# A change to a kernel

A Trainium2 kernel in raw Bass. Each change is traced through the code before it is run; then its result is given, and at the end why.

## The inputs

From the reference program:

~~~python
D_MODEL = 1024
BATCH = 1
SEQ = 256
DEPTH = 2
GRID_W = 64
CTX_LEN = 256
HEAD_DIM = 64
ATTN_SCALE = HEAD_DIM ** -0.5
CONV_A_CH = D_MODEL // 2
CONV_A_WIDTH = 31
CONV_B_CH = D_MODEL // 2
CONV_B_WIDTH = 3
CONV_SPLITS = [CONV_A_CH, 2 * CONV_A_CH, 2 * CONV_A_CH + CONV_B_CH, 2 * CONV_A_CH + 2 * CONV_B_CH]
CONV_IN_COLS = 2 * CONV_A_CH + 3 * CONV_B_CH
CONV_OUT_ROWS = CONV_A_CH + CONV_B_CH
GQA_Q_HEADS = (D_MODEL // 2) // HEAD_DIM
GQA_KV_HEADS = GQA_Q_HEADS // 4
NA_HEADS = (D_MODEL // 2) // HEAD_DIM
NA_WIN_ROWS = 8
NA_WIN_COLS = 16
Q_BLOCK = 128
ROPE_THETA = 10000.0
ROPE_AXIS_DIM = HEAD_DIM // 2
Q_COLS_C = GQA_Q_HEADS * HEAD_DIM
KV_COLS_C = GQA_KV_HEADS * HEAD_DIM
COLS_D = NA_HEADS * HEAD_DIM
ATTN_SPLITS = [Q_COLS_C, Q_COLS_C + KV_COLS_C, Q_COLS_C + 2 * KV_COLS_C,
               Q_COLS_C + 2 * KV_COLS_C + COLS_D, Q_COLS_C + 2 * KV_COLS_C + 2 * COLS_D]
ATTN_IN_COLS = Q_COLS_C + 2 * KV_COLS_C + 3 * COLS_D
N_GROUPS = 4
DEPTH_2 = 1
def setup_inputs(seed=0):
    out = dict(first_inputs(seed))
    for name, value in second_inputs(seed + 1).items():
        if name != "x":
            out[name + "_2"] = value
    return out
def setup_inputs(seed=0):
    import zlib
    import numpy as np
    out = dict(_drawn_inputs(seed))
    spreads = {}
    factors = {'ctx': 5.836,
     'ada_b': 4.859,
     'conv_a_dw_b': 8.0,
     'conv_a_ln_g': 8.0,
     'conv_a_ln_b': 8.0,
     'q_norm_g': 8.0,
     'k_norm_g': 8.0,
     'na_rel_bias': 8.0,
     'router_b1': 8.0,
     'router_b2': 8.0,
     'b_mod_2': 5.639,
     'norm1_g_2': 6.861,
     'ssm_a_re_2': 64.0,
     'ssm_a_im_2': 64.0,
     'ssm_log_dt_2': 64.0,
     'ssm_b_re_2': 64.0,
     'ssm_b_im_2': 64.0,
     'ssm_c_re_2': 64.0,
     'ssm_c_im_2': 64.0,
     'b_ssm_glu_2': 47.168,
     'kv_norm_g_2': 8.0,
     'idx_k_norm_g_2': 8.0,
     'norm2_g_2': 3.901}
    for name, (base, spread) in spreads.items():
        noise = np.random.default_rng([zlib.crc32(name.encode()), seed]).standard_normal(out[name].shape)
        drawn = base * np.exp(spread * noise) if base else spread * noise
        out[name] = jnp.asarray(drawn.astype(out[name].dtype))
    for name, factor in factors.items():
        out[name] = (out[name] * factor).astype(out[name].dtype)
    return out
~~~

## The kernel

This version passes the check below. Parts that the changes do not touch are left out, as marked.

~~~python
from contextlib import ExitStack
import numpy as np
import concourse.bass as bass
from concourse import mybir
ALU = mybir.AluOpType
ACT = mybir.ActivationFunctionType
F32 = mybir.dt.float32
F32R = mybir.dt.float32r
I32 = mybir.dt.int32
AX = mybir.AxisListType.X
P = 128
D = 1024
KD = D // P
SEQ = 256
TOK = 2 * SEQ
# ... lines 16 to 20 left out
CAP = 32
MOST = NE + 2 * TOK // CAP
RING = 6
SLOT = 4096
FFN = 2816
KF = FFN // P
PIECES = 36
EARLY = 4
EARLY_SUMMED = (4, 5, 6)
# ... lines 30 to 36 left out
TAPS = 31
# ... lines 38 to 48 left out
GELU_C = float(np.sqrt(2.0 / np.pi))
PARAM = dict(cond=16, cond2=8, ada_b0=48, ada_b1=48, b_mod=48, ln1_g=16, ln1_b=16, ln2_g=16, ln2_b=16,
# ... lines 51 to 53 left out
CONST = dict(ident=128, before=128, iota=SEQ, cos=64, sin=64, window=64, causal=512, rev=32, rev4=4, parity=2)
def places(widths):
    at, out = 0, {}
    for name, width in widths.items():
        out[name] = (at, width)
        at += width
    return out, at
PARAM_AT, PARAM_W = places(PARAM)
# ... lines 62 to 64 left out
        self.sem, self.n = sem, 0
# ... lines 66 to 68 left out
def weight_chunks(w):
    def rows(ap, c0, c1, k0=0, k1=None):
        v = ap.rearrange("(k p) n -> p k n", p=P)
        return v[:, k0:(k1 or v.shape[1]), c0:c1]
    def cols(ap, edges):
        return [rows(ap, a, b) for a, b in zip(edges, edges[1:])]
# ... lines 75 to 81 stand in the diff
    part = cols(w["attn_w_in"][0], [0, 512, 768, 1280, 1792, 2304])
    attn = iter([part[2]] + part[:2] + part[3:] + cols(w["attn_w_out"][0], [0, 512, 1024]))
    middle = [next(attn) if p is None else pieces[p] for p in MIDDLE]
    w_in = cols(w["w_in_2"][0], [0, 512, 1024, 1476, 1988, 2500, 3012, 3524])
    nothing = [None] * 2
    after = nothing + pieces[28:31] + w_in[:1] + nothing + w_in[1:5] + nothing + w_in[5:] + pieces[31:35]
    after += cols(w["w_ssm_glu_2"][0], [0, 1024, 2048])
    after += cols(w["w_attn_proj_2"][0], [0, 1024]) + pieces[35:] + cols(w["w_out_2"][0], [0, 512, 1024])
    edges = list(range(0, FFN, 512)) + [FFN]
    for a, b in zip(edges, edges[1:]):
        after += [rows(w["w_ffn_gate_2"][0], a, b), rows(w["w_ffn_up_2"][0], a, b)]
    after += [rows(w["w_ffn_down_2"][0], 0, D, k, min(k + 4, KF)) for k in range(0, KF, 4)]
    return before, middle, after
def two_blocks(nc, w, out):
    before, middle, after = weight_chunks(w)
    per_moe = 3 * NE
    start = {"before": 0, "moe0": len(before), "middle": len(before) + per_moe}
    start["moe1"] = start["middle"] + len(middle)
    start["after"] = start["moe1"] + per_moe
    with ExitStack() as ctx:
# ... lines 102 to 105 left out
        def rounded(name, of, first, width):
            return nc.alloc_sbuf_tensor_at(name, [P, width], F32R, offset=where[of] + 4 * first)
        where, widths = {}, {}
        sems = {}
        def sem(name):
            if name not in sems:
                sems[name] = ctx.enter_context(nc.semaphore(name))
            return sems[name]
# ... lines 114 to 124 left out
        mods = sb("mods", 96 + 96 + 48)
# ... lines 126 to 130 left out
        V_BANKS, A_BANKS = bank[:4], bank[4:]
        def v3(t, off, a, b):
            return t[:, off:off + a * b].rearrange("p (a b) -> p a b", a=a)
        def v4(t, off, a, b, c):
            return t[:, off:off + a * b * c].rearrange("p (a b c) -> p a b c", a=a, b=b)
        def pr(name, i=0, n=None):
            a, width = PARAM_AT[name]
            return par[:, a + i:a + (width if n is None else i + n)]
# ... lines 139 to 141 left out
        X = v3(x_t, 0, KD, TOK)
        H = v3(h_t, 0, KD, TOK)
# ... lines 144 to 146 left out
        MOD = [v3(mods, 0, 48, 2), v3(mods, 96, 48, 2), v3(mods, 192, 48, 1)]
        def mod(i, part, k, src):
            return MOD[i][:, part * 8 + k, src:src + 1]
        def chunk(n, k, cols):
            return v3(ring, (n % RING) * SLOT, k, cols)
        v_full, v_free, a_full, a_free = sem("v_full"), sem("v_free"), sem("a_full"), sem("a_free")
        slot_loaded = [sem(f"slot_loaded{i}") for i in range(RING)]
        marks = {}
        read_by = {}
        def conv_chunk(j):
# ... lines 157 to 163 stand in the diff
                return conv_chunk(5) + 2 + p - 12
            if p < 28:
                return start["middle"] + MIDDLE.index(p)
            return start["after"] + (2 + p - 28 if p < 31 else 16 + p - 31 + 3 * (p == 35))
        cond_pad, cond2_pad = v3(sm, 72, KD, 32), v3(par, PARAM_AT["c_im"][0], KD, 32)
        cond_kept = v3(par, PARAM_AT["rw"][0], KD, 32)
        def piece_rows(p):
            if p in (21, 22, 23):
                return b3[:, 5632 + P * (p - 21):5760 + P * (p - 21)]
            at = 5504 + P * (p // 2 if p < EARLY else p % 2) if p < 12 else (3584 + P * (p % 4) if p >= 28 else P * (p % 6))
            return b3[:, at:at + P]
        tok_in = v3(b12, 0, 4, D)
# ... lines 176 to 179 left out
        ya_pad, cb_pad = v4(b3, 0, 4, 2, PW), v4(b3, 4 * 2 * PW, 4, 2, QW)
# ... lines 181 to 184 left out
        acc = H
        h_tok = v3(b12, 0, 4, D)
# ... lines 187 to 198 left out
        slot_id, lane = b3[:, 5812:5813], sm[:, 26:27]
        n_chunks, key, later = [b3[:, 3616 + 40 * i:3649 + 40 * i] for i in range(3)]
        ahead, here, product, base_diag = [b3[:, 3744 + 32 * i:3776 + 32 * i] for i in range(4)]
# ... lines 202 to 251 left out
        def _(pe):
            lane = {"v": 0, "a": 0}
            def group(which, emit, b=None):
                n = lane[which]
                full, free, banks = (v_full, v_free, V_BANKS) if which == "v" else (a_full, a_free, A_BANKS)
                if n >= 4:
                    pe.wait_ge(free, n - 3)
                emit(banks[n % 4]).then_inc(full, 1)
                lane[which] = n + 1
            def taken():
                pe.wait_ge(v_free, lane["v"])
                if lane["a"]:
                    pe.wait_ge(a_free, lane["a"])
            left_out = [start["after"] + j for j, c in enumerate(after) if c is None]
            def loaded(n):
                loads = n // RING + 1 - sum(m < n and m % RING == n % RING for m in left_out)
                pe.wait_ge(slot_loaded[n % RING], 16 * loads)
            def done_with(n):
                read_by[n] = (lane["v"], lane["a"])
            def mark(name):
                marks[name] = (lane["v"], lane["a"])
            def sum_k(o, lhs, rhs, nk, parts=()):
                for k in range(nk):
                    for event, count in parts(k) if parts else ():
                        pe.wait_ge(sem(event), count)
                    last = pe.matmul(o, lhs(k), rhs(k), start=(k == 0), stop=(k == nk - 1))
                return last
            def channel_out(n, lanes, rhs, nk, ncols, ntok, parts=()):
                loaded(n)
                wt = chunk(n, nk, ncols)
# ... lines 282 to 286 left out
            def token_out(n, which, lhs, tiles, ncols, parts=()):
                loaded(n)
                wt = chunk(n, KD, ncols)
# ... lines 290 to 303 left out
            def to_four_banks(src, ntok):
                pe.wait_ge(v_free, lane["v"])
                spread_four(V_BANKS, src, ntok // 4, v_full)
                lane["v"] += 4
            def norm_sum(name, event, ones, parts):
                def emit(b):
                    for k, part in enumerate(parts):
                        pe.wait_ge(sem(f"{name}_{event}"), k + 1)
# ... lines 312 to 328 left out
            def transposes(b, pieces):
                for o, i in pieces:
                    last = pe.transpose(b[0:i.shape[-1], o:o + i.shape[0]], i, ident[0:i.shape[0], 0:i.shape[0]])
                return last
            def turn_state_weights(j):
                group("a", lambda b: transposes(b, [(P * i, s5w(4 * j + i)) for i in range(4)]))
            def moe(layer, tiles, pieces=((), (), ())):
                n0 = start[f"moe{layer}"]
                ntok = tiles * P
                half = ntok // 2
                def logits(b):
                    rw = par[:, PARAM_AT["rw"][0] + 288 * layer:]
                    for k in range(KD):
                        for event, count in made_by(2 * layer, k):
                            pe.wait_ge(sem(event), count)
# ... lines 344 to 353 left out
                pe.wait_ge(v_free, lane["v"])
                group("v", lambda b: transposes(b, [(P * c, logit_t[:, c * P:(c + 1) * P]) for c in range(tiles // 2)]))
                for i in range(2 * tiles):
                    t, half = i // 2, i % 2
# ... lines 358 to 377 left out
                            pe.matmul(v3(b, NE, tiles - 1, NE), cn("before"), sel[:, 1:tiles, :], start=False, stop=False)
# ... lines 379 to 422 left out
                pe.wait_ge(a_free, lane["a"])
                rows = value_rows.rearrange("p t n -> p (t n)")
# ... lines 425 to 428 left out
                def combine(n, half):
# ... lines 430 to 432 left out
                    pe.wait_ge(s["part_added"], n * KD + 4 * half + 8)
# ... lines 434 to 443 left out
                with pe.Fori(0, NE // 2) as pair:
                    for j in range(2):
                        e = pair * 2 + j
                        cs = [n0 + 3 * j + i for i in range(3)]
                        wg, wu, wd = chunk(cs[0], KD, HID), chunk(cs[1], KD, HID), chunk(cs[2], 4, D)
                        lower, upper = (bound[0], bound[1]) if j == 0 else (bound[1], bound[2])
                        with pe.Fori(lower, upper):
                            n = pe.snap(chunk_no)
                            pe.reg_add(chunk_no, chunk_no, 1)
                            def expert_loaded(i):
                                pe.wait_ge(slot_loaded[cs[i] % RING], pair * 16 + 16 * (cs[i] // RING + 1))
# ... lines 455 to 474 left out
                                pe.reg_load(bound[1], cum[0:1, bass.ds(e + 2, 1)])
                            expert_loaded(2)
                            pe.wait_ge(s["hid_ready"], n + 1)
                            pe.wait_ge(s["y_taken"], n + 1)
                            four_lanes(bank[2], hid_t.rearrange("p (k s) -> p k s", k=4), wd, 4, 256).then_inc(s["y_full"], 1)
# ... lines 480 to 491 stand in the diff
                loaded(n)
                wt = chunk(n, KD, 512)
                c = cond_pad if p < 21 else cond_kept if p < 24 else cond2_pad
                def emit(b):
                    for k in range(KD):
                        for j in range(4):
                            last = pe.matmul(b[32 * j:32 * j + 32, 0:P], c[:, k, :], wt[:, k, j * P:(j + 1) * P],
                                             start=(k == 0), stop=(k == KD - 1), tile_position=(0, 32 * j))
                    return last
                group("a", emit)
                done_with(n)
                mark(f"piece{p}")
            def turn_piece(p):
                pe.wait_ge(a_free, marks[f"piece{p}"][1])
                group("a", lambda b: transposes(b, [(0, piece_rows(p))]))
            def turn_pieces(ps):
                for p in ps:
                    pe.wait_ge(a_free, marks[f"piece{p}"][1])
                group("a", lambda b: transposes(b, [(P * i, piece_rows(p)) for i, p in enumerate(ps)]))
            def piece_step(p):
# ... lines 512 to 546 stand in the diff
                pe.wait_ge(sem("early_summed"), 2 * i + 2)
                def emit(b):
                    for j in range(4):
                        for src in range(2):
                            last = pe.matmul(b[:, 2 * j + src:2 * j + src + 1], wt[src][:, j * P:(j + 1) * P],
                                             ones_c[:, 0:1], start=True, stop=True)
                    return last
                group("v", emit)
                done_with(n)
            p = EARLY + len(EARLY_SUMMED)
            for j, which in enumerate("vaava"):
                n = conv_chunk(j)
                loaded(n)
                wt = chunk(n, KD, 512)
                for m in range(4):
                    if j:
# ... lines 563 to 569 stand in the diff
                    if j == 1 and m in (0, 2, 3):
                        early_sum((0, 2, 3).index(m))
                    if (j, m) in ((1, 3), (2, 1), (2, 3), (3, 1), (3, 3)):
                        piece_step(p)
                        p += 1
            turn_piece(11)
            mark("pieces")
            n = conv_chunk(5)
# ... lines 578 to 583 left out
            wt = chunk(n, KD, 512)
            pe.wait_ge(a_free, lane["a"])
            for m in range(4):
                for k in range(4, KD):
                    pe.matmul(A_BANKS[(lane["a"] + m) % 4][:, :], wt[:, k, m * P:(m + 1) * P], conv_y[:, k, :],
# ... lines 589 to 591 left out
            for m in range(4):
                def first_branch(b):
                    for k in range(4):
                        if m == 0:
                            pe.wait_ge(sem("conv_ya"), k + 1)
                        last = pe.matmul(b[:, :], wt[:, k, m * P:(m + 1) * P], conv_y[:, k, :], start=False, stop=(k == 3))
                    return last
                group("a", first_branch)
            done_with(n)
            channel_out(n + 1, "a", lambda k: conv_y[:, k, :], KD, 512, TOK)
            mark("y_conv")
# ... lines 603 to 670 left out
            for u in range(18):
# ... lines 672 to 675 left out
                if u == 2:
                    pe.wait_ge(a_free, lane["a"])
# ... lines 678 to 703 left out
            pe.wait_ge(a_free, lane["a"])
            mark("states_in")
            channel_out(n, "a", lambda k: U[:, k, :], KD, 512, SEQ, lambda k: [("u1_ready", k + 1)])
            pe.wait_ge(a_free, lane["a"])
# ... lines 708 to 760 left out
            def glu(j, m):
                if m == 0:
                    loaded(n + 20 + j)
                wt = chunk(n + 20 + j, 4, 1024)
# ... lines 765 to 780 left out
            def latent_score(u):
                h, t = u // 2, u % 2
                pe.wait_ge(v_free, marks[f"latent_query{h}"][0])
# ... lines 784 to 795 left out
            def latent_out(h):
                p0 = HD * (h % 2)
                pe.wait_ge(v_free, marks[f"mix{2 * h + 1}"][0])
# ... lines 799 to 828 left out
            pe.wait_ge(a_free, lane["a"])
# ... lines 830 to 835 left out
            for j in range(6):
                cols = min(512, FFN - 512 * j)
# ... lines 838 to 857 left out
            for c in range(4):
                wt = down_chunk(c)
# ... lines 860 to 878 left out
        def _(dv):
            step = Count(sem("dve_step"))
            taken = Count(v_free)
            def done():
                if step.n:
                    dv.wait_ge(step.sem, step.n)
                if taken.n:
                    dv.wait_ge(v_free, taken.n)
            def full():
                dv.wait_ge(v_full, taken.n + 1)
                return V_BANKS[taken.n % 4]
            def do(ins):
                step(ins)
                done()
# ... lines 893 to 905 left out
            def modulate(i, part, event, source=None, ks=range(KD)):
                for k in ks:
                    if source:
                        dv.wait_ge(sem(source), k + 1)
                    ins = dv.tensor_scalar(H[:, k, 0:SEQ], X[:, k, 0:SEQ], mod(i, part + 1, k, 0), mod(i, part, k, 0),
                                           ALU.mult, ALU.add)
                    ins.then_inc(sem(event), 1)
# ... lines 913 to 919 left out
            def modulate_scaled(norm, i, part, event, ks):
                for k in ks:
                    if k < KD - 1:
                        dv.wait_ge(sem(f"ln{norm}_scaled"), k + 2)
                    else:
                        dv.wait_ge(v_free, taken.n)
                    dv.tensor_scalar(H[:, k, 0:SEQ], X[:, k, 0:SEQ], mod(i, part + 1, k, 0), mod(i, part, k, 0),
                                     ALU.mult, ALU.add).then_inc(sem(event), 1)
# ... lines 928 to 932 left out
            def four_taken(ins):
                taken.n += 4
                return ins.then_inc(v_free, 4)
# ... lines 936 to 949 left out
            def moe(layer, tiles, prepare=None):
# ... lines 951 to 1006 left out
                if layer == 0:
# ... lines 1008 to 1037 left out
                    dv.sem_inc(v_free, 3)
# ... lines 1039 to 1059 left out
                own, both = picks[:, :, 0:tiles], v4(picked, 0, 2, tiles, CAP)
# ... lines 1061 to 1064 left out
                def place_tokens(n):
                    dv.wait_ge(s["picked"], n * 2 + 1)
                    tt(both, cn("iota", 0, CAP).unsqueeze(1).unsqueeze(1).broadcast_to([P, 2, tiles, CAP]),
                       own.unsqueeze(3).broadcast_to([P, 2, tiles, CAP]), ALU.is_equal).then_inc(s["picked"], 1)
# ... lines 1069 to 1080 left out
                def add_parts(n, half):
                    for j in range(4):
                        dv.wait_ge(s["part_full"], n * KD + 4 * half + j + 1)
                        a_ = acc[:, 2 * j + half, 0:ntok]
# ... lines 1085 to 1104 left out
            def residual(i, y, ntok, source, first):
                ready = Count(sem(f"ln{i}_ready"))
                for k in range(KD):
                    dv.wait_ge(source, first + k + 1)
                    ready(dv.scalar_tensor_tensor(X[:, k, 0:ntok], X[:, k, 0:ntok], ALPHA, y[:, k, 0:ntok],
                                                  ALU.mult, ALU.add))
            def block_norm(i, ntok):
                centre_and_scale(f"ln{i}", X[:, :, 0:ntok], KD, ntok)
            dv.memset(ones_d[:, :], 1.0 / D).then_inc(sem("ones"), 1)
            dv.memset(ones_m[:, :], 1.0 / 512).then_inc(sem("ones"), 1)
            dv.memset(ones_c[:, :], 1.0).then_inc(sem("ones"), 1)
            dv.memset(eps["ln"], LN_EPS).then_inc(sem("ones"), 1)
            dv.memset(eps["rms"], RMS_EPS).then_inc(sem("ones"), 1)
            step(dv.memset(cond_pad, 0.0))
# ... lines 1119 to 1141 stand in the diff
                dv.wait_ge(slot_loaded[n % RING], 16 * (n // RING + 1))
                second = second_sum[i]
                for k in range(KD):
                    for src, o in ((1, second), (0, wt[:, 0, :])):
                        c = cond_s[:, k, src:src + 1]
                        if k == 0:
                            step(dv.tensor_scalar(o, wt[:, 0, :], c, None, ALU.mult))
                            continue
                        dv.wait_ge(step.sem, step.n - 1 + (1 - src if k == KD - 1 else 0))
                        ins = dv.scalar_tensor_tensor(o, wt[:, k, :], c, o, ALU.mult, ALU.add)
# ... lines 1152 to 1155 left out
            def take_early(i):
                b = full()
                at = 4 * EARLY_SUMMED[i]
                taken(dv.tensor_copy(MOD[0][:, at:at + 4, :], v3(b, 0, 4, 2)))
# ... lines 1160 to 1162 left out
            do(dv.tensor_reduce(lane, b12[:, 4096:4224], AX, ALU.add))
            do(dv.tensor_scalar(sm[:, 27:28], lane, 1.0 / CAP, 0.5 - 0.5 / CAP, ALU.mult, ALU.subtract))
            do(dv.tensor_scalar(sm[:, 27:28], sm[:, 27:28], ROUND, ROUND, ALU.add, ALU.subtract))
            do(dv.scalar_tensor_tensor(lane, sm[:, 27:28], -float(CAP), lane, ALU.mult, ALU.add))
            step(dv.tensor_scalar(pick[:, :], lane.broadcast_to([P, P]), 0.0, None, ALU.is_equal))
# ... lines 1168 to 1171 left out
            do(dv.tensor_scalar(order[:, NE:NE + 1], lane, 2.0, 4096.0, ALU.is_lt, ALU.mult))
            do(tt(order[:, NE:NE + 1], order[:, NE:NE + 1], lane, ALU.subtract))
            step(dv.tensor_scalar(by_rank, lane, 2.0, None, ALU.is_ge))
            step(dv.scalar_tensor_tensor(first_two, lane, 2.0, lane, ALU.is_lt, ALU.mult))
            do(dv.tensor_scalar(order[:, NE:NE + 1], order[:, NE:NE + 1], float(NE), None, ALU.add))
# ... lines 1177 to 1192 left out
            for tap in range(TAPS):
                for m in range(4):
                    o = a_val[:, m, :].rearrange("p (s n) -> p s n", s=2)
                    src = ya_pad[:, m, :, tap:tap + SEQ]
                    wt = pr("dwa", m * TAPS + tap, 1)
# ... lines 1198 to 1202 left out
                    else:
                        dv.wait_ge(step.sem, step.n - 3 + m)
                        dv.scalar_tensor_tensor(o, src, wt, o, ALU.mult, ALU.add).then_inc(sem("cln_ready"), 1)
# ... lines 1206 to 1213 left out
            for tap in range(3):
                for m in range(4):
                    o = a_sig[:, m, :].rearrange("p (s n) -> p s n", s=2)
                    src = cb_pad[:, m, :, tap:tap + SEQ]
                    wt = pr("dwb", m * 3 + tap, 1)
# ... lines 1219 to 1227 left out
            dv.wait_ge(a_free, marks["pieces"][1])
# ... lines 1229 to 1232 left out
            dv.tensor_copy(st[:, 0:1], mods[:, 0:1]).then_inc(sem("mods_ready"), 1)
# ... lines 1234 to 1244 left out
            residual(1, H, TOK, sem("y_moe0"), 0)
# ... lines 1246 to 1293 left out
            at = 0
# ... lines 1295 to 1303 left out
            dv.tensor_scalar(st[:, 0:at], st[:, 0:at], 1.0 / HD, RMS_EPS, ALU.mult, ALU.add).then_inc(sem("head_stats"), 1)
# ... lines 1305 to 1352 left out
            dv.tensor_copy(cond2_pad[:, :, 2:3], cond2_s.unsqueeze(2)).then_inc(sem("s5_expanded"), 1)
# ... lines 1354 to 1360 left out
            def stat(i, u):
                at = 64 + 8 * i + 2 * (u % 4)
# ... lines 1363 to 1430 left out
            for m in range(4):
                first = marks["states_in"][1]
                dv.wait_ge(a_full, first + m + 1)
                dv.tensor_copy(xs_t[:, m, :], A_BANKS[(first + m) % 4][:, 0:SEQ]).then_inc(a_free, 1)
            dv.wait_ge(a_free, first + 4)
            scan, gelu = Count(sem("scan_done")), Count(sem("y_gelu"))
            def run_states(i):
                z = turned[i % 2]
                cos_t, sin_t = phases[i]
                both = lambda a: a.unsqueeze(2).broadcast_to([P, 4, 2, SEQ])
# ... lines 1441 to 1476 left out
            def dsa_variances():
                sq = pr("b_im", 0, 384)
                at = [0, 128, 192, 320]
# ... lines 1480 to 1593 left out
            first = marks["y_block2"][1] - 8
            for k in range(KD):
                dv.wait_ge(a_full, first + k + 1)
# ... lines 1597 to 1603 left out
            for k in range(KD):
# ... lines 1605 to 1608 left out
                dv.tensor_scalar(U[:, k, :], X2[:, k, :], pr("final", k, 1), None, ALU.mult).then_inc(sem("x_gained"), 1)
# ... lines 1610 to 1617 left out
        def _(ac):
            taken = Count(a_free)
            def full():
                ac.wait_ge(a_full, taken.n + 1)
                return A_BANKS[taken.n % 4]
            def act(o, i, f, **kw):
                return ac.activation(o, i, f, **kw)
            def modulate(i, part, event, source=None, ks=range(KD)):
                for k in ks:
                    if source:
                        ac.wait_ge(sem(source), k + 1)
                    ins = act(H[:, k, SEQ:TOK], X[:, k, SEQ:TOK], ACT.Identity, scale=mod(i, part + 1, k, 1),
                              bias=mod(i, part, k, 1))
                    ins.then_inc(sem(event), 1)
            def square(name, z, nk, sq, source):
                for k in range(nk):
                    if source == f"{name}_centred" and k == nk - 1:
                        ac.wait_ge(v_free, marks[f"{name}_mean"][0])
# ... lines 1636 to 1646 left out
            def scaled(name, k, nk):
                if k < nk - 1:
                    ac.wait_ge(sem(f"{name}_scaled"), k + 2)
                else:
                    ac.wait_ge(v_free, marks[f"{name}_inverse"][0])
# ... lines 1652 to 1657 left out
            def modulate_scaled(norm, i, part, event):
                for k in range(KD):
                    scaled(f"ln{norm}", k, KD)
                    for src in range(2):
                        if src or k < 2:
                            cols = slice(src * SEQ, (src + 1) * SEQ)
                            ins = act(H[:, k, cols], X[:, k, cols], ACT.Identity, scale=mod(i, part + 1, k, src),
                                      bias=mod(i, part, k, src))
                    ins.then_inc(sem(event), 1)
            def shift(name, i_shift, event):
                for k in range(KD):
                    scaled(name, k, KD)
                    act(U[:, k, :], U[:, k, :], ACT.Identity, bias=mod(2, i_shift, k, 0)).then_inc(sem(event), 1)
            def given_to_vector(n):
                taken.n += n
            def gated(i, part, ntok, o):
                for m in range(KD):
                    b = full()
                    for src in range(ntok // SEQ):
                        ins = act(o[:, m, src * SEQ:(src + 1) * SEQ], b[:, src * SEQ:(src + 1) * SEQ], ACT.Copy,
                                  scale=mod(i, part, m, src))
                    taken(ins)
            def moe(layer, tiles, pieces=((), (), ())):
# ... lines 1681 to 1684 left out
                for i in range(2 * tiles):
                    b, t, half = full(), i // 2, i % 2
                    rows = h_tok[:, t, 512 * half:512 * half + 512].rearrange("p (m k q) -> p m q k", m=2, k=KD)
# ... lines 1688 to 1717 left out
                for t in range(tiles):
                    ins = act(value_rows[:, t, :], b[:, 0:P], ACT.Copy, scale=ones_m[:, t:t + 1])
                taken(ins)
                for i in range(4):
                    b = full()
                    taken(act(spread[:, i, 0:ntok], b[:, 0:ntok], ACT.Copy))
                act(y_sb, cn("iota"), ACT.Copy, scale=0.0).then_inc(s["y_taken"], 1)
                ac.wait_ge(sem(f"table_ready{layer}"), 1 if layer else 2)
                total = ac.value_load(cum[0:1, NE:NE + 1], min_val=1, max_val=MOST)
                with ac.Fori(0, total) as n:
# ... lines 1728 to 1730 left out
                    act(y_sb, bank[2][:, 0:256], ACT.Copy).then_inc(s["y_taken"], 1)
                fetch_root()
                if layer == 0:
                    ac.wait_ge(sem("moe_done0"), 1)
                    for k in range(KD):
                        for src in range(2):
                            cols = slice(src * SEQ, (src + 1) * SEQ)
                            ins = act(H[:, k, cols], acc[:, k, cols], ACT.Copy, scale=mod(0, 5, k, src))
                        ins.then_inc(sem("y_moe0"), 1)
            first = PARAM_AT["ada_b1"][0]
            ac.dma_start(par[:, 0:first], w["params"][:, 0:first]).then_inc(sem("params"), 16)
# ... lines 1742 to 1744 left out
            act(sm[:, 0:16], pr("cond"), ACT.Silu).then_inc(sem("cond_ready"), 1)
            act(cond2_s, pr("cond2"), ACT.Silu).then_inc(sem("cond_ready"), 1)
            ac.wait_ge(sem("dve_step"), 2)
            ac.wait_ge(sem("cond_ready"), 2)
            act(cond_pad[:, :, 0:2], cond_s, ACT.Copy).then_inc(sem("cond_padded"), 1)
            act(cond_pad[:, :, 2:3], cond2_s.unsqueeze(2), ACT.Copy).then_inc(sem("cond_padded"), 1)
            def take_tokens(ks):
# ... lines 1752 to 1758 stand in the diff
                b = full()
                taken(act(MOD[i][:, at:at + 4, :], v3(b, 0, 4, 32)[:, :, c:c + width], ACT.Copy))
            def take_piece(p):
                b = full()
                taken(act(piece_rows(p), b[:, 0:P], ACT.Copy))
            def piece_step(p):
# ... lines 1765 to 1781 stand in the diff
            for j, (dst, f) in enumerate(((None, None), (a_sig, ACT.Sigmoid), (c_gate, ACT.Copy), (None, None),
                                          (b_gate, ACT.Copy))):
                for m in range(4):
                    if dst is not None:
                        b = full()
                        taken(act(dst[:, m, :], b[:, :], f))
# ... lines 1788 to 1790 left out
            take_turned(11)
            ac.wait_ge(sem("consts"), 32)
            fetch_root()
            take_mean(TOK)
            square("cln", a_val, 4, cln_sq, "cln_centred")
            root("cln_", TOK)
            for m in range(4):
# ... lines 1798 to 1804 stand in the diff
            modulate_scaled(0, 0, 3, "h2_a0")
            moe(0, 4, ROUTER0)
            take_piece(18)
            take_piece(19)
            norm_stats(1, TOK, lambda: take_piece(20))
            modulate_scaled(1, 1, 0, "h_a1")
            act(dt, pr("log_dt"), ACT.Exp).then_inc(sem("dt_ready"), 1)
            for m in range(4):
                b = full()
                taken(act(qd_t[:, m, :], b[:, 0:SEQ], ACT.Copy))
            b = full()
            for i, p in enumerate(NORM1[:2]):
                ins = act(MOD[1][:, 4 * (p - 12):4 * (p - 12) + 4, :], v3(b, P * i, 4, 32)[:, :, 0:2], ACT.Copy)
            taken(ins)
            take_turned(NORM1[2])
            ac.wait_ge(sem("angle_ready"), 1)
            act(mag, ta, ACT.Exp).then_inc(sem("angle_done"), 1)
            act(sinv, turn, ACT.Sin, scale=TWO_PI).then_inc(sem("angle_done"), 1)
            act(cosv, cosv, ACT.Sin, scale=TWO_PI).then_inc(sem("angle_done"), 1)
            ac.wait_ge(sem("head_stats"), 1)
            act(st[:, 36:60], st[:, 0:24], ACT.Sqrt).then_inc(sem("head_stats"), 1)
            for m in range(4):
                b = full()
                taken(act(kd_t[:, m, :], b[:, :], ACT.Copy))
            for t in range(4):
                b = full()
                taken(act(vd_tok[:, t, :], b[:, :], ACT.Copy))
            def exponentials(u):
                for i in range(2):
# ... lines 1834 to 1839 left out
                    at = 2 * (u % 4) + i
                    act(prob[u % 3][i], bank[2 * (u % 2) + i][:, :], ACT.Exp, scale=SCALE, bias=st[:, 72 + at:73 + at],
                        accum_out=st[:, 80 + at:81 + at]).then_inc(sem("exp_done"), 1)
            exponentials(0)
            for u in range(17):
# ... lines 1845 to 1850 left out
                for i in range(2):
# ... lines 1852 to 1854 left out
                    act(prob_t[i].rearrange("p k n -> p (k n)"), bank[4 + i][:, :], ACT.Copy).then_inc(sem("pt_taken"), 1)
# ... lines 1856 to 1894 left out
            def phase(i):
                cos_t, sin_t = phases[i]
                ac.wait_ge(sem("phase_ready"), i + 1)
                act(sin_t, sin_t, ACT.Sin, scale=TWO_PI).then_inc(sem("phase_done"), 1)
                act(cos_t, cos_t, ACT.Sin, scale=TWO_PI).then_inc(sem("phase_done"), 1)
            def gelu_tanh(i):
                ac.wait_ge(sem("gelu_arg"), i + 1)
                act(gelu_t, gelu_t, ACT.Tanh, scale=GELU_C).then_inc(sem("gelu_tanh"), 1)
# ... lines 1903 to 1919 left out
            for t in range(2):
                b, cols = full(), slice(t * P, (t + 1) * P)
# ... lines 1922 to 1969 left out
            for m in range(KF):
                b = full()
                if m >= 4:
                    ac.wait_ge(v_free, marks["ffn"][0] + m - 3)
# ... lines 1974 to 1980 left out
            for t in range(2):
                act(fin[:, t, 512:1024], bank[3 + t][:, :], ACT.Copy, scale=st[:, 8 + t:9 + t]).then_inc(sem("fin_a"), 1)
        @block.gpsimd
        def _(po):
            step = Count(sem("pool_step"))
            def do(ins):
                step(ins)
                po.wait_ge(step.sem, step.n)
            def gain(i, j, ntok, name):
                for k in range(KD):
                    for event, count in made_by(i, k):
                        po.wait_ge(sem(event), count)
                    po.tensor_scalar(X[:, k, 0:ntok], X[:, k, 0:ntok], pr(f"{name}_g", 8 * j + k, 1),
                                     pr(f"{name}_b", 8 * j + k, 1), ALU.mult, ALU.add).then_inc(sem(f"x_normed{i}"), 1)
            for layer, tiles in ((0, 4), (1, 2)):
# ... lines 1996 to 2007 left out
                with po.Fori(0, total) as n:
# ... lines 2009 to 2013 left out
                    po.tensor_scalar(slot_id, slot_id, float(CAP), None, ALU.add).then_inc(weigh_step, 1)
# ... lines 2015 to 2019 left out
                if layer == 0:
# ... lines 2021 to 2023 left out
                    for h in range(HEADS):
                        po.wait_ge(sem("bias_in"), 16 * 2 * HEADS)
                        z = bias[h].rearrange("p (r c) -> p r c", r=6)
                        ins = po.tensor_tensor(z, z, cn("window").unsqueeze(1).broadcast_to([P, 6, 64]), ALU.add)
# ... lines 2028 to 2032 left out
            for i in range(4):
                cos_t, sin_t = phases[i]
                it = cn("iota").unsqueeze(1).broadcast_to([P, 4, SEQ])
                th = turn[:, 4 * i:4 * i + 4].unsqueeze(2).broadcast_to([P, 4, SEQ])
# ... lines 2037 to 2042 left out
            po.wait_ge(sem("gate_open"), 1)
            po.tensor_tensor(val, val, sig, ALU.mult).then_inc(sem("gated_ssm"), 1)
            po.wait_ge(sem("gated_ssm"), 1)
            po.tensor_tensor(sga, sga, val, ALU.mult).then_inc(sem("gated_ssm"), 1)
        @block.sync
# ... lines 2048 to 2058 stand in the diff
                for j, src in enumerate(chunks[first:], first):
                    n = start[name] + j
                    if n >= RING:
                        v, a = read_by[n - RING]
                        sp.wait_ge(v_full, v)
                        if a:
                            sp.wait_ge(a_full, a)
                    load(n, src)
            def load_bias():
                sp.wait_ge(v_full, marks["heads_turned"][0])
                sp.wait_ge(a_full, marks["heads_turned"][1])
                for h in range(HEADS):
                    for rr in range(2):
                        src = w["row_bias"][h, :, 1 - rr:7 - rr, :].rearrange("q r c -> q (r c)")
                        sp.dma_start(bias[h][64 * rr:64 * rr + 64, :], src).then_inc(sem("bias_in"), 16)
            def experts(layer):
# ... lines 2075 to 2078 left out
                for j in range(6):
                    v, a = read_by[n0 + j - RING]
                    sp.wait_ge(v_full, v)
                    if a:
                        sp.wait_ge(a_full, a)
                    load(n0 + j, ws[j % 3][j // 3])
                sp.wait_ge(sem(f"table_ready{layer}"), 1 if layer else 2)
                finished = [sem(f"{k}{layer}") for k in ("gate_full", "up_full", "y_full")]
                with sp.Fori(1, NE // 2) as pair:
                    for j in range(2):
                        done = sp.value_load(cum[0:1, bass.ds(pair * 2 + (j - 1), 1)], min_val=1, max_val=MOST)
                        expert = pair * 2 + j
                        if layer == 0:
                            expert = sp.value_load(expert_at[0:1, bass.ds(pair * 2 + j, 1)], min_val=0, max_val=NE - 1)
                        for i in range(3):
                            c = n0 + 3 * j + i
                            sp.wait_ge(finished[i], done)
                            src = ws[i][bass.ds(expert, 1)].rearrange("e p k n -> (e p) k n")
                            sp.dma_start(chunk(c, src.shape[1], src.shape[2]), src).then_inc(slot_loaded[c % RING], 16)
                total = [sp.value_load(cum[0:1, i:i + 1], min_val=1, max_val=MOST) for i in (NE - 1, NE)]
                return total, finished
            def after_experts(layer, name, chunks):
                total, finished = experts(layer)
                for j in range(RING):
                    if chunks[j] is None:
                        continue
                    sp.wait_ge(finished[j % 3], total[j // 3])
                    load(start[name] + j, chunks[j])
                straight_from(name, chunks, RING)
            def straight_from(name, chunks, first):
                for j in range(first, len(chunks)):
                    n = start[name] + j
                    if chunks[j] is None:
                        continue
                    if chunks[j - RING] is None:
                        sp.wait_ge(sem("scan_done"), 8)
                    else:
                        v, a = read_by[n - RING]
                        sp.wait_ge(v_full, v)
# ... lines 2118 to 2130 stand in the diff
            straight_from("middle", middle, 14)
            after_experts(1, "after", after)
            o = out[0].rearrange("(t p) d -> p t d", p=P)
            for t in range(2):
                sp.wait_ge(sem("fin_v"), t + 1)
                sp.wait_ge(sem("fin_a"), t + 1)
                sp.dma_start(o[:, t, :], fin[:, t, :]).then_inc(sem("stored"), 16)
            sp.wait_ge(sem("stored"), 32)
_WHOLE = ["x", "ctx", "ada_w", "w_mod_2", "conv_w_in", "conv_w_out", "attn_w_in", "attn_w_out",
          "expert_w_gate", "expert_w_up", "expert_w_down", "w_in_2", "w_ssm_glu_2", "w_attn_proj_2", "w_out_2",
          "w_ffn_gate_2", "w_ffn_up_2", "w_ffn_down_2"]
def packed_params(a):
    def cols(v):
        return v.reshape(-1, P).T
    def rows(v):
        return np.broadcast_to(v.reshape(1, -1), (P, v.size))
# ... lines 2147 to 2152 left out
    parts = dict(
        cond=np.stack([cols(a["c"]), cols(a["c_ctx"])], 2).reshape(P, 16), cond2=cols(a["c_2"]),
        ada_b0=cols(a["ada_b"][0]), ada_b1=cols(a["ada_b"][1]), b_mod=cols(a["b_mod_2"]),
        ln1_g=cols(a["ln1_g"]), ln1_b=cols(a["ln1_b"]), ln2_g=cols(a["ln2_g"]), ln2_b=cols(a["ln2_b"]),
        dw_b=cols(a["conv_a_dw_b"]), cln_g=cols(a["conv_a_ln_g"]), cln_b=cols(a["conv_a_ln_b"]),
        dwa=taps(a["conv_a_dw_w"]), dwb=taps(a["conv_b_dw_w"]),
        norm1=cols(a["norm1_g_2"]), norm2=cols(a["norm2_g_2"]), final=cols(a["final_g_2"]),
        ssm_d=cols(a["ssm_d_2"]), b_glu=cols(a["b_ssm_glu_2"]),
# ... lines 2161 to 2164 left out
        kv_g=rows(a["kv_norm_g_2"]), ki_g=rows(a["idx_k_norm_g_2"]), q_g=rows(a["q_norm_g"]), k_g=rows(a["k_norm_g"]),
# ... lines 2166 to 2171 left out
def packed_consts():
# ... lines 2173 to 2180 left out
    first = np.clip(qc - 8, 0, grid_w - 16)[:, None]
# ... lines 2182 to 2203 left out
~~~

## The check

Each version is built for the chip and then run in the instruction-level simulator with its race detector on. The run must end, and the outputs must be finite and agree with the reference within bounds. A version can fail by a data race, a semaphore race, a deadlock, NaN or inf, wrong values, a read of memory that it has not written, or a refusal by the build. The simulator fills memory that was never written with NaN and refuses most reads of bytes that still belong to an earlier tile.

## Change 1, to the kernel above

~~~diff
--- before.py
+++ after.py
@@ -75,7 +75,8 @@
     six = list(range(0, 6 * D + 1, 512))
     pieces = cols(w["ada_w"][0], six) + cols(w["ada_w"][1], six) + cols(w["w_mod_2"][0], six)
     conv = cols(w["conv_w_in"][0], range(0, 2561, 512))
-    before = [pieces[0], pieces[2], conv[0], pieces[1], pieces[3]] + pieces[EARLY:EARLY + 2]
+    quarters = [[rows(w["ada_w"][0], at + 256 * q, at + 256 * q + 256) for at in (0, D)] for q in range(EARLY)]
+    before = quarters[:2] + [conv[0]] + quarters[2:] + pieces[EARLY:EARLY + 2]
     for j, c in enumerate((1, 3, 4, 2), 1):
         before += [conv[c]] + (pieces[EARLY + 2 * j:EARLY + 2 * j + 2] if j < 4 else [])
     before += cols(w["conv_w_out"][0], [0, 512, 1024]) + pieces[12:18]
@@ -157,7 +158,7 @@
             return EARLY + 3 * j - (j == 5) * 2 if j else 2
         def piece_chunk(p):
             if p < EARLY:
-                return (0, 3, 1, 4)[p]
+                return (0, 1, 3, 4)[p]
             if p < 12:
                 return EARLY + 3 * ((p - EARLY) // 2) + 1 + (p - EARLY) % 2
             if p < 18:
@@ -480,12 +481,12 @@
                 combine(total, 0)
                 combine(total, 1)
             pe.wait_ge(sem("params"), 32)
-            pe.wait_ge(sem("x_in"), 64)
             pe.wait_ge(sem("ones"), 5)
-            def turn_tokens(ks):
-                for k in ks:
-                    group("va"[k % 2], lambda b: transposes(b, [(P * t, tok_in[:, t, k * P:(k + 1) * P]) for t in range(4)]))
-            turn_tokens(range(4))
+            def turn_tokens(q):
+                pe.wait_ge(sem(f"quarter{q}" if q else "x_in"), (32, 64, 64, 48)[q])
+                for k in (2 * q, 2 * q + 1):
+                    group("a", lambda b: transposes(b, [(P * t, tok_in[:, t, k * P:(k + 1) * P]) for t in range(4)]))
+            turn_tokens(0)
             pe.wait_ge(sem("cond_padded"), 2)
             def piece(p):
                 n = piece_chunk(p)
@@ -512,35 +513,36 @@
                 piece(p)
                 if p not in (EARLY + len(EARLY_SUMMED), LATENT[0]):
                     turn_piece(p - 1)
-            def early_pieces(a, b):
-                piece(a)
-                piece(b)
-                turn_piece(a)
-                turn_piece(b)
-            early_pieces(0, 2)
-            mark("mods_low")
-            pe.wait_ge(sem("x_high"), 64)
-            turn_tokens(range(4, KD))
-            n, first = conv_chunk(0), lane["v"]
-            pe.wait_ge(sem("conv_low"), 16)
-            wt = chunk(n, KD, 512)
-            for m in range(4):
-                pe.wait_ge(v_free, first + m - 3)
-                for k in range(4):
+            def early_piece(q):
+                pe.wait_ge(sem(f"quarter{q}"), (16, 64, 64, 48)[q])
+                piece(q)
+            def early_turn(q):
+                turn_piece(q)
+                mark(f"mods{q}")
+            def conv_quarter(b, q, m):
+                for k in (2 * q, 2 * q + 1):
                     if m == 0:
                         pe.wait_ge(sem("h_v0"), k + 1)
                         pe.wait_ge(sem("h_a0"), k + 1)
-                    pe.matmul(V_BANKS[(first + m) % 4][:, :], wt[:, k, m * P:(m + 1) * P], H[:, k, :],
-                              start=(k == 0), stop=False)
-            early_pieces(1, 3)
-            mark("mods")
-            def high_half(b, wt, m):
-                for k in range(4, KD):
-                    if m == 0:
-                        pe.wait_ge(sem("h_v0"), k + 1)
-                        pe.wait_ge(sem("h_a0"), k + 1)
-                    last = pe.matmul(b[:, :], wt[:, k, m * P:(m + 1) * P], H[:, k, :], start=False, stop=(k == KD - 1))
+                    last = pe.matmul(b[:, :], conv0[:, k, m * P:(m + 1) * P], H[:, k, :], start=(k == 0), stop=(k == KD - 1))
                 return last
+            early_piece(0)
+            early_turn(0)
+            turn_tokens(1)
+            conv0, first = chunk(conv_chunk(0), KD, 512), lane["v"]
+            for q in range(3):
+                if q == 0:
+                    pe.wait_ge(sem("conv_in"), 16)
+                for m in range(4):
+                    if q == 0 and first + m > 3:
+                        pe.wait_ge(v_free, first + m - 3)
+                    conv_quarter(V_BANKS[(first + m) % 4], q, m)
+                    if m == 1:
+                        early_piece(q + 1)
+                    if m == 2:
+                        early_turn(q + 1)
+                if q < 2:
+                    turn_tokens(q + 2)
             def early_sum(i):
                 n = piece_chunk(EARLY_SUMMED[i])
                 wt = [chunk(n, KD, 512)[:, 0, :], second_sum[i]]
@@ -563,7 +565,7 @@
                         group(which, lambda b: sum_k(b[:, :], lambda k: wt[:, k, m * P:(m + 1) * P],
                                                      lambda k: H[:, k, :], KD))
                     else:
-                        group(which, lambda b: high_half(b, wt, m))
+                        group(which, lambda b: conv_quarter(b, 3, m))
                     mark(f"conv{j}_{m}")
                     if m == 3:
                         done_with(n)
@@ -1119,23 +1121,17 @@
             step(dv.memset(b3[:, :], 0.0))
             dv.wait_ge(sem("params"), 32)
             done()
-            def take_tokens(ks):
-                for k in ks:
-                    b = full()
-                    taken(dv.tensor_copy(X[:, k, :], b[:, :]))
-            take_tokens((0, 2))
-            for half, event in enumerate(("mods_low", "mods")):
-                dv.wait_ge(a_free, marks[event][1])
+            for q in range(EARLY):
+                dv.wait_ge(a_free, marks[f"mods{q}"][1])
                 for part in range(2):
-                    at = 8 * part + 4 * half
-                    m = MOD[0][:, at:at + 4, :]
-                    do(dv.scalar_tensor_tensor(m, m, float(part), pr("ada_b0", at, 4).unsqueeze(2).broadcast_to([P, 4, 2]),
-                                               ALU.add, ALU.add))
+                    at = 8 * part + 2 * q
+                    m = MOD[0][:, at:at + 2, :]
+                    step(dv.scalar_tensor_tensor(m, m, float(part), pr("ada_b0", at, 2).unsqueeze(2).broadcast_to([P, 2, 2]),
+                                                 ALU.add, ALU.add))
+                done()
                 dv.tensor_copy(st[:, 0:1], mods[:, 0:1]).then_inc(sem("mods_ready"), 1)
-                dv.wait_ge(sem("mods_ready"), half + 1)
-                modulate(0, 0, "h_v0", ks=range(4 * half, 4 * half + 4))
-                if half == 0:
-                    take_tokens((4, 6))
+                dv.wait_ge(sem("mods_ready"), q + 1)
+                modulate(0, 0, "h_v0", ks=(2 * q, 2 * q + 1))
             def early_sum(i):
                 n = piece_chunk(EARLY_SUMMED[i])
                 wt = chunk(n, KD, 512)
@@ -1752,7 +1748,11 @@
                 for k in ks:
                     b = full()
                     taken(act(X[:, k, :], b[:, :], ACT.Copy))
-            take_tokens((1, 3))
+            take_tokens((0, 1))
+            def take_quarter(q):
+                b = full()
+                both = MOD[0][:, 0:16, :].rearrange("p (s k) c -> p s k c", s=2)[:, :, 2 * q:2 * q + 2, :]
+                taken(act(both, v4(b, 0, 2, 2, 32)[:, :, :, 0:2], ACT.Copy))
             def take_turned(p):
                 i, c, width = (p // 12, 0, 2) if p < 24 else (2, 2, 1)
                 at = 4 * (p % 12)
@@ -1765,17 +1765,13 @@
                 take_piece(p)
                 if p not in (EARLY + len(EARLY_SUMMED), LATENT[0]):
                     take_turned(p - 1)
-            for half in range(2):
-                for p in (half, half + 2):
-                    take_piece(p)
-                for p in (half, half + 2):
-                    take_turned(p)
-                ac.wait_ge(sem("mods_ready"), half + 1)
-                ac.wait_ge(v_free, 2 + 2 * half)
+            for q, ahead in enumerate(((2, 3), (4, 5), (6, 7), ())):
+                take_piece(q)
+                take_quarter(q)
+                ac.wait_ge(sem("mods_ready"), q + 1)
                 ac.wait_ge(a_free, taken.n)
-                modulate(0, 0, "h_a0", ks=range(4 * half, 4 * half + 4))
-                if half == 0:
-                    take_tokens((5, 7))
+                modulate(0, 0, "h_a0", ks=(2 * q, 2 * q + 1))
+                take_tokens(ahead)
             ac.dma_start(par[:, first:], w["params"][:, first:]).then_inc(sem("consts"), 16)
             ac.dma_start(con[:, P:], w["consts"][:, P:]).then_inc(sem("consts"), 16)
             p = EARLY + len(EARLY_SUMMED)
@@ -1798,7 +1794,7 @@
                 scaled("cln", m, 4)
                 act(a_val[:, m, :], a_val[:, m, :], ACT.Silu, scale=pr("cln_g", m, 1), bias=pr("cln_b", m, 1)) \
                     .then_inc(sem("conv_ya"), 1)
-            ac.wait_ge(sem("mods_ready"), 3)
+            ac.wait_ge(sem("mods_ready"), EARLY + 1)
             fetch_root()
             gated(0, 2, TOK, H)
             norm_stats(0, TOK)
@@ -2048,11 +2044,11 @@
         def _(sp):
             x_rows = w["x"][0].rearrange("(t p) d -> p t d", p=P)
             c_rows = w["ctx"][0].rearrange("(t p) d -> p t d", p=P)
-            def load_tokens(cols, event):
-                for t in range(2):
-                    sp.dma_start(tok_in[:, t, cols], x_rows[:, t, cols]).then_inc(sem(event), 16)
-                    sp.dma_start(tok_in[:, 2 + t, cols], c_rows[:, t, cols]).then_inc(sem(event), 16)
-            load_tokens(slice(0, 512), "x_in")
+            def load_tokens(q):
+                cols = slice(256 * q, 256 * q + 256)
+                event = sem(f"quarter{q}" if q else "x_in")
+                sp.dma_start(tok_in[:, 0:2, cols], x_rows[:, :, cols]).then_inc(event, 16)
+                sp.dma_start(tok_in[:, 2:4, cols], c_rows[:, :, cols]).then_inc(event, 16)
             def load(n, src):
                 sp.dma_start(chunk(n, src.shape[1], src.shape[2]), src).then_inc(slot_loaded[n % RING], 16)
             def straight(name, chunks, first=0):
@@ -2118,13 +2114,15 @@
                         if a:
                             sp.wait_ge(a_full, a)
                     load(n, chunks[j])
-            load(0, before[0])
-            load(1, before[1])
-            load_tokens(slice(512, D), "x_high")
-            sp.dma_start(chunk(2, KD, 512)[:, 0:4, :], before[2][:, 0:4, :]).then_inc(sem("conv_low"), 16)
-            load(3, before[3])
-            load(4, before[4])
-            sp.dma_start(chunk(2, KD, 512)[:, 4:KD, :], before[2][:, 4:KD, :]).then_inc(slot_loaded[2], 16)
+            for q in range(EARLY):
+                load_tokens(q)
+                n = piece_chunk(q)
+                shift, scale = before[n]
+                sp.dma_start(chunk(n, KD, 512)[:, :, 0:256], shift).then_inc(sem(f"quarter{q}"), 16)
+                sp.dma_start(chunk(n, KD, 512)[:, :, 256:512], scale).then_inc(slot_loaded[n], 16)
+                ks = slice(2 * q, 2 * q + 2)
+                sp.dma_start(chunk(2, KD, 512)[:, ks, :], before[2][:, ks, :]) \
+                    .then_inc((sem("conv_in"), sem("quarter1"), sem("quarter2"), slot_loaded[2])[q], 16)
             straight("before", before, 5)
             after_experts(0, "middle", middle[:14])
             load_bias()
~~~

### Trace

1. Hunks in order.
- `weight_chunks`: pieces 0..3 become `quarters`, pairs of 256-column views (shift, scale). `before` keeps its length.
- `piece_chunk`: now `(0, 1, 3, 4)`.
- PE start: `x_in` 64 becomes 32. `turn_tokens(q)` puts all its groups on lane a.
- PE middle: `early_piece`, `early_turn` and `conv_quarter` replace the half scheme, with sems `quarter0..3` and `conv_in`.
- PE conv loop: `high_half` becomes `conv_quarter(b, 3, m)`.
- DVE: its token copies go, and four mods rounds with `mods{q}` marks appear.
- ACT: `take_quarter`, four rounds, and `mods_ready` at `EARLY + 1`.
- SP: token loads move into a loop with the chunk 0, 1, 3, 4 and conv0 pieces.

2. Chunk numbering. `quarters[:2] + [conv[0]] + quarters[2:] + pieces[4:6]` gives quarters at 0, 1, 3, 4, conv0 at 2, and pieces 4, 5 at 5, 6. `conv_chunk(0)` is 2, and `piece_chunk(4)` = 4+0+1+0 = 5. The list-valued entries are consumed only by `shift, scale = before[n]`; `straight("before", before, 5)` starts beyond them. Numbering holds.

3. DMA semaphore totals.
- `x_in`: two token DMAs, 32.
- `quarter0`: shift, 16.
- `quarter1`: tokens 32 + shift 16 + conv rows k=2,3 16 = 64.
- `quarter2`: the same with k=4,5, 64.
- `quarter3`: 32 + 16 = 48.
- `conv_in`: 16.
- `slot_loaded[0,1,3,4]`: 16 each from the scale half; `slot_loaded[2]`: 16 from k=6,7.

The waits are `(32, 64, 64, 48)` for tokens and `(16, 64, 64, 48)` for pieces. The Trainium skill's DMA page warns that a partial sum over DMAs in flight on one semaphore proves nothing. Does any wait ask for a partial sum? None does; each equals the full total at that stage.

The next increment of `slot_loaded[0]` is chunk 6, which SP issues only after `read_by[0]`. That is recorded after `loaded(0)` has been met and piece 0 has run.

4. Lane a order.
- PE: k0, k1, piece0, turn0, k2, k3, piece1 (q=0, m=1), turn1 (m=2), k4, k5, piece2, turn2, k6, k7, piece3, turn3. That is 16 groups.
- ACT: `take_tokens((0, 1))`, then piece, quarter, tokens `(2, 3)`; piece, quarter, `(4, 5)`; piece, quarter, `(6, 7)`; piece, quarter, `()`.

The two sequences are identical. Marks `mods0..3` are 4, 8, 12, 16.

5. Data meaning. Piece q holds `[shift 256q.., scale D+256q..]`, so column tiles j=0,1 are shift for k=2q,2q+1 and j=2,3 are scale. After the transpose, column 32j+c holds them. `v4(b, 0, 2, 2, 32)[:, :, :, 0:2]` is [P, s, k, c] with j = 2s+k. The destination `"p (s k) c -> p s k c"` sliced `2q:2q+2` has shape [P,2,2,2]. Shapes agree, and `mod(i, part, k)` reads index `8*part + k`. DVE adds the bias at `8*part + 2*q`, width 2, with `float(part)` making 1+scale. Correct. The operand has three free dims and fp32 PSUM input to ScalarE, which is legal.

6. Do pieces 0 and 1 collide in `piece_rows`? `p // 2` sends both to 5504, and both 2 and 3 to 5632, while formerly the simultaneous pairs were (0,2) and (1,3). ACT writes piece 1's rows after `take_quarter(0)`, whose `full()` waited `a_full` for turn0, the transpose that reads the old rows. PE's `turn_piece(1)` waits `a_free` at `marks["piece1"][1]` = 7, the new copy. Ordered on both sides. The `b3` memset precedes through `ac.wait_ge(sem("dve_step"), 2)`.

7. DVE reads of X. All X tiles now come from ACT. For q=0, `dv.wait_ge(a_free, 4)` covers copies 1 and 2; for q=1, 8 covers copies 5 and 6; for q=3, 16 covers 13 and 14. ACT's own modulate waits `a_free, taken.n` (4, 8, 12, 16) and `mods_ready` q+1. The removed `ac.wait_ge(v_free, 2 + 2 * half)` protected X tiles that DVE used to write; no such writer remains. The two `step(...)` adds touch disjoint columns, and `done()` precedes the copy that increments `mods_ready`. Both modulate calls use scalars complete by then. ACT's next `take_quarter` writes k=2q+2.. only, disjoint from the k DVE may still be reading.

8. conv0 accumulation. Lane v is 0 on entry, so `first` = 0. For q=0, k=0 has start=True in V_BANKS[m]; q=1,2 continue. The closing groups n=0..3 use `banks[n % 4]` = the same banks, with no wait needed, and stop at k=7. Pieces and turns interleaved between them use A banks, so `first_mm` clearing stays out of these banks. H waits at m=0: q=0 needs counts 1,2; q=1 needs 3,4; q=2 needs 5,6; q=3 needs 7,8. Weight rows are covered by `conv_in`, then `quarter1`, then `quarter2`, then `loaded(2)`.

9. Deadlock question. conv q=1 needs mods1, whose turn is issued in q=0 at m=2, and tokens 2,3, turned before the loop. q=2 needs turn2 (in q=1) and k4,k5 (after q=0). q=3 needs turn3 (in q=2) and k6,k7 (after q=1). DVE and ACT in each round depend only on those lane a groups and each other: DVE waits a_free, ACT then waits `mods_ready`. The first SP loads wait for nothing. No cycle.

10. Ring reuse. `read_by[0]` = (0, 3), `read_by[1]` = (0, 7), `read_by[2]` = (4, 16), `read_by[3]` = (0, 11), `read_by[4]` = (0, 15). `sp.wait_ge(v_full, 0)` is new, since v was formerly at least 2 here. It is trivially met, and the a count alone proves the piece finished. A wait for 0 is an ordinary form in raw Bass (a memcpy loop's first trip waits on `i*32` = 0). Chunk 8 overwrites conv0 only after v_full 4, the last conv0 group.

11. Later lane positions. Before conv1, lane v was 8 and is now 4; lane a was 12 and is now 16. Both change by a multiple of 4, so bank rotation is unchanged. At (1,0) `early_sum` is v group n=4 and waits v_free 1, conv0_0 taken; formerly n=8 waited 5, the same event. DVE's `taken` starts at 0, matching.

12. `mods_ready`: four rounds plus the later one at `marks["pieces"]` make 5, and ACT waits `EARLY + 1` = 5. The name `ahead` becomes local to the ACT function; no printed ACT line uses the outer `ahead` slice. Left-out lines could name `mods_low`, `x_high` or an absolute count; nothing printed does. Semaphore names rise by three net, and the full count cannot be formed.

13. Weighing. No fault was found. The riskiest new access is the shared `piece_rows` of pieces 0 and 1, closed by `take_quarter`'s `full()` before the next `take_piece`. Next is the conv0 accumulation split over four visits, closed by `first` = 0 matching `banks[n % 4]`. Residual risk lies in left-out lines. The forecast is that the version passes.

Verdict before the run: it passes the check (chance of passing: 85 in 100).

### Result

The version passed the check. It also gave the right result on a Trainium2 chip.

## Why change 1 passed

A near version failed with a data race:

~~~text
RaceCondition: Single-core race (core 0)
READ(mods_60) without proper synchronization with prior op WRITE(mods_60) which is DVE instruction #260, but this READ is only synchronized with DVE instructions through #259.
Prior Instruction I-5683 : DVE TensorTensor wait:S[a_free]>=38 out=[dt.float32@mods_60_set+32:[[240, 128], [1, 64]]] in=[dt.float32@mods_60_set+32:[[240, 128], [1, 64]], dt.float32@par_54_set+40:[[3488, 128], [1, 32], [0, 2]]] op=AluOpType.add  update:S[dve_step]++1
[cut]
~~~

From that version to this one:

~~~diff
--- before.py
+++ after.py
@@ -1795,5 +1795,5 @@
                 act(a_val[:, m, :], a_val[:, m, :], ACT.Silu, scale=pr("cln_g", m, 1), bias=pr("cln_b", m, 1)) \
                     .then_inc(sem("conv_ya"), 1)
-            ac.wait_ge(sem("mods_ready"), 3)
+            ac.wait_ge(sem("mods_ready"), EARLY + 1)
             fetch_root()
             gated(0, 2, TOK, H)
~~~

Early modulation now finishes in four rounds, so DVE increments `mods_ready` four times in its early rounds instead of twice. The increment after `dv.wait_ge(a_free, marks["pieces"][1])` becomes the fifth. Before `gated(0, 2, TOK, H)` ACT must see that fifth one, because `gated` takes its scale from `mod(0, 2, m, src)`, index 16 and up of `MOD[0]`. `ac.wait_ge(sem("mods_ready"), EARLY + 1)` asks for 5.

The near version kept 3, which the third early round already meets. ACT had passed 4 in its own last round, so the wait ordered nothing new. The message fits: the unordered write is a DVE add to `mods` at offset 32, 64 elements wide, waiting on `a_free` 38, with a `par` operand 32 columns wide. That is the bias add for the remaining pieces. The reader was synchronised only through #259. The reading instruction is cut from the message, so ACT's first `gated` activation is the likely one; the only differing line stands two lines before the `gated` call, with `fetch_root()` between.

The rule comes from the code and the message: a semaphore wait is an absolute count, and it covers a write only if the count includes an increment that fires when that write completes or later.

The other main risks also hold: ACT takes all 16 early lane a groups in PE's order, and each conv0 visit uses the bank its closing group uses.

The trace in hindsight. Step 12 decided it: "four rounds plus the later one" make 5, and ACT waits `EARLY + 1` = 5. This is exactly the count the near version got wrong, though step 13 ranked `piece_rows` and the conv0 split as riskier. Recounted: 8 token groups, 4 pieces and 4 turns make 16 on lane a; lane v goes from 8 to 4 before conv1. Step 12 left open whether left-out lines name `mods_low`, `x_high` or an absolute count, and whether the semaphore total fits. The pass settles these for the build and simulator, and the chip run gave the right result.

To carry over. When a loop that increments a semaphore changes its trip count, recount every later absolute wait on that semaphore, and check that the new value includes the increment that fires once the write the waiter reads is complete.
